# A change to a kernel

A Trainium2 kernel in raw Bass for eight cores. Each change is traced through the code before it is run; then its result is given, and at the end why.

## The inputs

From the reference program:

~~~python
D_MODEL = 1024
BATCH = 1
SEQ = 512
DEPTH = 2
Q_BLOCK = 128
SB_HEADS = 8
SB_HEAD_DIM = 64
MLA_HEADS = 8
MLA_NOPE_DIM = 64
MLA_ROPE_DIM = 32
MLA_V_DIM = 64
MLA_Q_RANK = 768
MLA_KV_RANK = 256
ROPE_THETA = 10000.0
CONV_WIDTH = D_MODEL
CONV_K = 3
D_FF = 2816
LN_EPS = 1e-5
RMS_EPS = 1e-6
DEEPNORM_ALPHA = (2 * DEPTH) ** 0.25
DEEPNORM_BETA = (8 * DEPTH) ** -0.25
N_EVEN = (DEPTH + 1) // 2
N_ODD = DEPTH // 2
SB_WIDTH = SB_HEADS * SB_HEAD_DIM
MLA_WIDTH = MLA_HEADS * MLA_V_DIM
MIX_IN_SPLITS = (SB_WIDTH, 2 * SB_WIDTH, 3 * SB_WIDTH,
                 3 * SB_WIDTH + MLA_Q_RANK, 3 * SB_WIDTH + MLA_Q_RANK + MLA_KV_RANK)
MIX_IN_WIDTH = 3 * SB_WIDTH + MLA_Q_RANK + MLA_KV_RANK + MLA_ROPE_DIM
kernel_name = "hybrid_stickbreak_mla_shortconv_macaron"
_drawn_inputs = setup_inputs
def setup_inputs(seed: int = 0) -> dict:
    key = jax.random.key(seed)
    ks = jax.random.split(key, 16)
    n = lambda k, shape: jax.random.normal(k, shape, jnp.float32)
    mix_out_in = SB_WIDTH + MLA_WIDTH
    return {
        "x": n(ks[0], (BATCH, SEQ, D_MODEL)),
        "ln_g": 1.0 + 0.02 * n(ks[1], (DEPTH, 3, D_MODEL)),
        "ln_b": 0.02 * n(ks[2], (DEPTH, 3, D_MODEL)),
        "ffn_w_gate": _dense(ks[3], (DEPTH, 2, D_MODEL, D_FF), D_MODEL),
        "ffn_w_up": _dense(ks[4], (DEPTH, 2, D_MODEL, D_FF), D_MODEL),
        "ffn_w_down": _dense(ks[5], (DEPTH, 2, D_FF, D_MODEL), D_FF, DEEPNORM_BETA),
        "mix_w_in": _dense(ks[6], (N_EVEN, D_MODEL, MIX_IN_WIDTH), D_MODEL),
        "mla_q_norm_g": 1.0 + 0.02 * n(ks[7], (N_EVEN, MLA_Q_RANK)),
        "mla_w_uq": _dense(ks[8], (N_EVEN, MLA_Q_RANK, MLA_HEADS * (MLA_NOPE_DIM + MLA_ROPE_DIM)), MLA_Q_RANK),
        "mla_kv_norm_g": 1.0 + 0.02 * n(ks[9], (N_EVEN, MLA_KV_RANK)),
        "mla_w_ukv": _dense(ks[10], (N_EVEN, MLA_KV_RANK, MLA_HEADS * (MLA_NOPE_DIM + MLA_V_DIM)), MLA_KV_RANK),
        "mix_w_out": _dense(ks[11], (N_EVEN, mix_out_in, D_MODEL), mix_out_in, DEEPNORM_BETA),
        "conv_w_in": _dense(ks[12], (N_ODD, D_MODEL, 3 * CONV_WIDTH), D_MODEL),
        "conv_w": _dense(ks[13], (N_ODD, CONV_K, CONV_WIDTH), CONV_K),
        "conv_w_out": _dense(ks[14], (N_ODD, CONV_WIDTH, D_MODEL), CONV_WIDTH, DEEPNORM_BETA),
    }
def setup_inputs(seed=0):
    import zlib
    import numpy as np
    out = dict(_drawn_inputs(seed))
    spreads = {}
    factors = {'mla_q_norm_g': 8.0, 'mla_kv_norm_g': 8.0}
    for name, (base, spread) in spreads.items():
        noise = np.random.default_rng([zlib.crc32(name.encode()), seed]).standard_normal(out[name].shape)
        drawn = base * np.exp(spread * noise) if base else spread * noise
        out[name] = __import__('jax').numpy.asarray(drawn.astype(out[name].dtype))
    for name, factor in factors.items():
        out[name] = (out[name] * factor).astype(out[name].dtype)
    return out
~~~

## The kernel

This version passes the check below. Parts that the changes do not touch are left out, as marked.

~~~python
from contextlib import ExitStack
import numpy as np
import concourse.bass as bass
from concourse import mybir
F32 = mybir.dt.float32
F32R = mybir.dt.float32r
ALU = mybir.AluOpType
ACT = mybir.ActivationFunctionType
AX = mybir.AxisListType
CORES = 8
P = 128
S = 512
D = 1024
F = 2816
KT = D // P
TT = S // P
FT = F // P
HALF = D // 2
OWN = S // CORES
HALO = 2
R = OWN + HALO
UNIT = 2048
SLOTS = 3
CHUNK = 256
CHUNKS = F // CHUNK
ALPHA = 4.0 ** 0.25
LN_EPS = 1e-5
RMS_EPS = 1e-6
SB_W = 512
HEADS = 8
# ... lines 31 to 40 left out
GROUP = HEADS // 2
# ... lines 42 to 52 left out
U_UKV = U_VSB + 2
# ... lines 54 to 56 left out
U_CONV = U_FFN3 + 3 * CHUNKS
U_COUT = U_CONV + 12
U_FFN4 = U_COUT + 4
UNITS = U_FFN4 + 3 * CHUNKS
WIDTH = [UNIT] * UNITS
for _u in list(range(U_CQ, U_QSB)) + list(range(U_UQ, U_KSB)):
    WIDTH[_u] = 2 * Q_RANK
for _u in range(U_CKV, U_UQ):
    WIDTH[_u] = 4 * CKV
# ... lines 66 to 93 stand in the diff
C_TRI, C_ONES, C_OWN_ROWS, C_REST_COLS, C_TRI_OWN = (C_MIXER + P * n for n in range(5))
C_KEEP = C_MIXER + 5 * P
C_PEN = C_KEEP + TT * R
# ... lines 97 to 100 left out
def ffn_units(base):
    a, b, d = [], [], []
    for i in range(CHUNKS):
        a.append(base + (2 * i if i < 2 else 3 * i - 1))
        b.append(a[i] + 1)
        d.append(base + (3 * i + 4 if i < CHUNKS - 1 else 3 * CHUNKS - 1))
    return a, b, d
POOL_UNITS = {0: [U_CQ + 3, U_QSB + 1], 1: [U_OUT + 2, U_OUT + 3, U_FFN2]}
POOL_LO = [u for units in POOL_UNITS.values() for u in units]
def build_trunk(nc, x, stream, ln_g, ln_b, q_norm_g, kv_norm_g, taps_in, consts, out):
    with ExitStack() as ctx:
        at = [16512]
        def place(name, shape, dt, offset=None):
            size = int(np.prod(shape[1:])) * 4
            if offset is None:
                offset = at[0]
                at[0] += size + -size % 32
# ... lines 118 to 123 stand in the diff
        cst_at = at[0]
        cst = place("cst", [P, C_COLS], F32)
        qg = place("qg", [P, Q_RANK], F32)
# ... lines 127 to 143 left out
        xn = place("xn", [P, TT, D], F32)
        h = place("h", [P, FT, S], F32)
        left_at = at[0]
        left_hi = [place(f"left_hi{s}", [P, 2, S], F32R) for s in range(2)]
        left_lo = [place(f"left_lo{s}", [P, 2, S], F32R) for s in range(2)]
        tail_at = at[0]
        gs = place("gs", [P, 2, S], F32)
        more_left_at = left_at + 8448
        tail_at = more_left_at + 4 * UNIT
        KB = 1024
# ... lines 154 to 173 left out
        more_at = [z0 + 8 * KB * n for n in range(4)] + [spare_at, spare_at + 8 * KB, more_left_at, cst_at + 4 * C_MIXER]
        xo_hi = place("xo_hi", [P, KT, R], F32R, left_at)
        xo_lo = place("xo_lo", [P, KT, R], F32R, left_at + 2112)
        mixT_hi = place("mixT_hi", [P, KT, R], F32R, left_at)
        mixT_lo = place("mixT_lo", [P, KT, R], F32R, left_at + 2112)
        hT_hi = [place(f"hT_hi{n}", [P, 2, R], F32R, left_at + 4224 + 544 * n) for n in range(2)]
        hT_lo = [place(f"hT_lo{n}", [P, 2, R], F32R, left_at + 5312 + 544 * n) for n in range(2)]
        cqT_hi = place("cqT_hi", [P, QK, R], F32R, left_at + 10624)
        cqT_lo = place("cqT_lo", [P, QK, R], F32R, left_at + 12224)
        h_nat = [place(f"h_nat{n}", [P, CHUNK], F32, tail_at + KB * n) for n in range(2)]
        g_nat = place("g_nat", [P, CHUNK], F32, tail_at + 2 * KB)
        u_nat = place("u_nat", [P, SB_W], F32, tail_at)
        c_nat = place("c_nat", [P, SB_W], F32, tail_at + 2 * KB)
# ... lines 187 to 202 stand in the diff
        keep = cst[:, C_KEEP:C_KEEP + TT * R].rearrange("p (t q) -> p t q", t=TT)
        penalty = cst[:, C_PEN:C_PEN + TT * R].rearrange("p (t q) -> p t q", t=TT)
        causal = cst[0:R, C_CAUSAL:C_CAUSAL + S]
# ... lines 206 to 214 left out
        raw_full = [sem(f"raw_full{s}") for s in range(RAW_SLOTS)]
        gb_full = sem("gb_full")
        out_stored = sem("out_stored")
        w_hi_done = sem("w_hi_done")
        w_lo_done = sem("w_lo_done")
        pool_lo_done = sem("pool_lo_done")
        unit_done = sem("unit_done")
        y_done = sem("y_done")
        turned = sem("turned")
        xT_hi_done = sem("xT_hi_done")
        xT_ready = sem("xT_ready")
# ... lines 226 to 280 left out
        mix_hi_done = sem("mix_hi_done")
        mix_ready = sem("mix_ready")
        g_done = sem("g_done")
        ho_done = sem("ho_done")
        ho_turned = sem("ho_turned")
        hT_hi_done = sem("hT_hi_done")
        hT_ready = sem("hT_ready")
        c_copied = sem("c_copied")
# ... lines 289 to 298 stand in the diff
                return y_done, 2 * TT + 2 * n
            return unit_done, u + 1 - sum(last < u for last in STAGE_LAST)
        def lo_done(u):
            if u in POOL_LO:
# ... lines 303 to 309 stand in the diff
        SPARE_BANK = 0
        KSB_BANKS = (2, 3, 7, 6)
        MLA_S_BANKS, MLA_T_BANKS, PV_BANKS = (0, 1), (3, 6), (4, 5)
        CONV_TURN_BANKS = ((3, 6), (7, 0))
        ROWS = {1: R, 2: R, 3: R, 4: OWN, 5: OWN}
# ... lines 315 to 321 stand in the diff
                    more[4]: (q_turned, 1), more[5]: (mla_pv_done, GROUP), more[6]: done(U_UQ + 2),
                    more[7]: (max_ready, HEADS)}
            def load_unit(u):
# ... lines 325 to 335 stand in the diff
                sp.dma_start(xn[:, t, :], x[t * P:(t + 1) * P, :]).then_inc(x_in[t], 16)
            sp.dma_start(ident, consts[:, C_IDENT:C_IDENT + P]).then_inc(ident_in, 16)
            for t in range(TT):
                load_x(t)
            for cut, part in zip(FIRST_CUTS, first_in):
                sp.dma_start(raw[0][:, cut], stream[0, :, cut]).then_inc(part, 16)
            load_unit(1)
            load_unit(2)
            sp.dma_start(cst[:, P:C_COLS], consts[:, P:C_COLS]).then_inc(consts_in, 16)
            sp.dma_start(taps[:], taps_in).then_inc(consts_in, 16)
            for u in range(SLOTS, UNITS):
                load_unit(u)
            for half in range(2):
                cut = slice(half * HALF, (half + 1) * HALF)
                sp.wait_ge(x_done, TT + 2 * 4 + half + 1)
                sp.dma_start(out[:, cut], xn[0:OWN, 0, cut]).then_inc(out_stored, 16)
            sp.wait_ge(out_stored, 32)
        @block.tensor
        def _(pe):
            def product3(dst, left, right, first, last, **more):
                pe.matmul(dst, left[0], right[0], start=first, stop=False, **more)
# ... lines 357 to 366 stand in the diff
                for kt in range(KT):
                    mm = pe.transpose(ps[:, 2 * t + kt // 4, (kt % 4) * P:(kt % 4 + 1) * P],
                                      xn[:, t, kt * P:(kt + 1) * P], ident)
# ... lines 370 to 388 left out
            for i in range(CHUNKS):
                for n, (read, last) in enumerate(((silu_done, silu_done), (h_done, h_done))):
# ... lines 391 to 395 left out
                    hi, lo = words(u, KT)
# ... lines 397 to 406 left out
            def project_down(u, t, half, f, first, last):
                j = u - U_DOWN
                hi, lo = (w[:, f, half * HALF:(half + 1) * HALF] for w in words(u, 2))
# ... lines 410 to 448 left out
            def rank_units(u0, n_units, left, between=None):
                kts = 2 * n_units
                for u in range(u0, u0 + n_units):
                    wait_unit(u)
                    hi, lo = words(u, 2)
# ... lines 454 to 461 left out
            def wide_units(u0, bank, left, halves_ready=None):
                for u in (u0, u0 + 1):
# ... lines 464 to 466 left out
                    hi, lo = words(u, 4)
# ... lines 468 to 534 left out
            def cumulate(g):
                pe.wait_ge(stick_ready, g + 1)
                for i in range(TT):
                    if i == 0:
                        parts = [(0, C_TRI_OWN)] + [(j, C_REST_COLS) for j in range(1, TT)]
                    else:
                        parts = [(0, C_OWN_ROWS), (i, C_TRI)] + [(j, C_ONES) for j in range(i + 1, TT)]
# ... lines 542 to 553 left out
            def values(u, tiles):
                hi, lo = words(u, 4)
# ... lines 556 to 578 left out
            hi, lo = words(U_UKV, 4)
# ... lines 580 to 617 left out
            def out_unit(u0, y, left, u, last):
                wait_unit(u)
                hi, lo = words(u, 2)
                for half in range(2):
                    cut = slice(half * HALF, (half + 1) * HALF)
                    for k in range(2):
                        kt = 2 * (u - u0) + k
                        mm = own_product(y[half], HALF, left(kt), (hi[:, k, cut], lo[:, k, cut]), kt == 0,
                                         last and k == 1)
                    if last:
                        mm.then_inc(y_done, 1)
                if not last:
                    mm.then_inc(unit_done, 1)
# ... lines 631 to 636 left out
            pe.wait_ge(mix_ready, 2)
# ... lines 638 to 640 left out
            pe.wait_ge(mix_ready, 4)
# ... lines 642 to 649 left out
            pe.wait_ge(mix_ready, 6)
            out_unit(U_OUT, Y_BANKS[1], mix_left, U_OUT + 2, False)
            pe.wait_ge(mix_ready, 8)
# ... lines 653 to 660 stand in the diff
                for _ in range(n):
                    pe.matmul(ps[:, SPARE_BANK, 0:P], ident, ident, start=True, stop=True)
# ... lines 663 to 678 stand in the diff
                    pe.wait_ge(ho_done, CHUNKS * nth + i + 1)
                    for f in range(2):
                        mm = pe.transpose(ps[:, 2 + i % 2, f * rows_n:(f + 1) * rows_n],
                                          h_nat[i % 2][0:rows_n, f * P:(f + 1) * P], ident[0:rows_n, 0:rows_n])
                    mm.then_inc(ho_turned, 1)
                def down(i):
                    u, last = d[i], i == CHUNKS - 1
                    wait_unit(u)
                    pe.wait_ge(hT_ready, CHUNKS * nth + i + 1)
                    hi, lo = words(u, 2)
                    for half in range(2):
                        cut = slice(half * HALF, (half + 1) * HALF)
                        for f in range(2):
                            mm = own_product(Y_BANKS[k][half], HALF, h_left(i, f), (hi[:, f, cut], lo[:, f, cut]),
                                             i == 0 and f == 0, last and f == 1)
                        if last:
                            mm.then_inc(y_done, 1)
                    if not last:
                        mm.then_inc(unit_done, 1)
                for i in range(CHUNKS + 1):
                    if i < CHUNKS:
                        if i >= 2:
                            pe.wait_ge(ho_done, CHUNKS * nth + i - 1)
# ... lines 702 to 706 left out
                    if i < CHUNKS:
                        if i == 0:
                            own_ready(k, 1)
# ... lines 710 to 720 stand in the diff
                    mm = pe.matmul(ps[:, bank, m * R:(m + 1) * R], src[0:R, m * P:(m + 1) * P], halo_first,
                                   start=True, stop=True)
                mm.then_inc(ub_turned, 1)
            for j in range(2):
                for n, read in enumerate((c_copied, u_done, b_copied)):
                    if j == 1:
                        pe.wait_ge(read, 1)
                    wide_units(U_CONV + 6 * j + 2 * n, n, xo_left,
                               (lambda half: own_ready(4, half)) if j == n == 0 else None)
                    if j == 1 and n == 0:
# ... lines 731 to 744 stand in the diff
            def step(inst):
# ... lines 746 to 760 stand in the diff
                    act.activation(xT_hi[:, 4 * half:4 * half + 4, t * P:(t + 1) * P],
# ... lines 762 to 778 stand in the diff
                    act.wait_ge(*done(U_DOWN + j - 2))
                act.activation(left_hi[j % 2][:], h[:, 2 * j:2 * j + 2, :], ACT.Copy).then_inc(left_hi_done, 1)
            for t in range(TT):
                turn_hi(t, t)
            for cut, part, signal in zip(FIRST_CUTS, first_in, (first_hi_done, w_hi_done)):
                act.wait_ge(part, 16)
                act.activation(w_hi[0][:, cut], raw[0][:, cut], ACT.Copy).then_inc(signal, 1)
            split_hi(1)
            split_hi(2)
            for i in range(CHUNKS):
                for c in range(2):
                    act.wait_ge(*((half_done, 2 * i + 1) if c == 0 else done(2 * i)))
                    if i >= 1:
                        act.wait_ge(h_done, 2 * (i - 1) + c + 1)
                    act.activation(gs[:, c, :], ps[:, 4 * (i % 2) + c, :], ACT.Silu).then_inc(silu_done, 1)
# ... lines 794 to 888 left out
            def mla_turned_copy(n):
# ... lines 890 to 892 left out
                act.activation(pT[n // PAIR % 2][:, :, n % PAIR, :],
                               ps[:, MLA_T_BANKS[n % 2], 0:TT * R].rearrange("p (t q) -> p t q", t=TT),
                               ACT.Copy).then_inc(pT_copied, 1)
# ... lines 896 to 906 left out
            act.wait_ge(mla_pv_done, GROUP)
# ... lines 908 to 910 left out
            def own_ffn(k, base, nth):
                a, b, d = ffn_units(base)
# ... lines 913 to 971 stand in the diff
                split_hi(u + 1 + SLOTS)
                act.wait_ge(*done(u + 1))
                if j == 1:
                    act.wait_ge(u_done, 1)
                act.activation(c_nat[0:R, :], ps[0:R, 0, :], ACT.Copy).then_inc(c_copied, 1)
                split_hi(u + 2 + SLOTS)
# ... lines 978 to 998 stand in the diff
            def step(inst):
                inst.then_inc(dve_step, 1)
                steps[0] += 1
# ... lines 1002 to 1012 stand in the diff
                    dve.wait_ge(xT_hi_done, 2 * m + half + 1)
                    k4 = slice(4 * half, 4 * half + 4)
                    dve.tensor_tensor(xT_lo[:, k4, t * P:(t + 1) * P],
# ... lines 1016 to 1028 stand in the diff
                return [slice(half * HALF, (half + 1) * HALF) for half in range(2)]
            def norm_stats(n, rows_n, t, banks, scale, stage):
# ... lines 1031 to 1043 stand in the diff
                step(dve.bn_aggr(mean_var[rows_, :], stats[rows_, :, :].rearrange("p a b -> p (a b)")))
                settle()
                dve.tensor_scalar(veps[rows_, :], mean_var[rows_, 1:2], LN_EPS / scale ** 2, None,
                                  ALU.add).then_inc(var_ready, 1)
            def norm_apply(n, rows_n, t, stage):
                rows_ = slice(0, rows_n)
                dve.wait_ge(gb_full, 32 * (stage + 1))
                for cut in halves() if stage else [slice(0, D)]:
# ... lines 1052 to 1055 left out
                    dve.scalar_tensor_tensor(xn[rows_, t, cut], xn[rows_, t, cut], rstd[rows_, :], gb[rows_, 1, cut],
                                             ALU.mult, ALU.add).then_inc(x_done, 1)
            def close_own(k, scale):
                norm_stats(TT + k - 1, ROWS[k], 0, Y_BANKS[k], scale, k)
                norm_apply(TT + k - 1, ROWS[k], 0, k)
            def left_low(j):
                dve.wait_ge(left_hi_done, j + 1)
                dve.tensor_tensor(left_lo[j % 2][:], h[:, 2 * j:2 * j + 2, :], left_hi[j % 2][:],
                                  ALU.subtract).then_inc(left_ready, 1)
# ... lines 1065 to 1103 left out
            def root_mean(col, n_cols, width, scale):
                rows_ = slice(0, R if col == 0 else P)
# ... lines 1106 to 1222 left out
            def mla_norm(n):
# ... lines 1224 to 1227 left out
                dve.tensor_scalar(p, p, p_sum[0:R, n:n + 1], None, ALU.mult).then_inc(p_ready, 1)
# ... lines 1229 to 1238 left out
            mix_pairs_low(GROUP, 1)
            close_own(1, 1.0)
            def own_ffn(k, base, nth):
# ... lines 1242 to 1295 stand in the diff
            turn_own_lo(2, U_FFN3 + 1)
            split_lo(U_FFN3 + 2)
            own_ffn(3, U_FFN3, 1)
            turn_own_lo(3, U_CONV + 1)
            split_lo(U_CONV + 2)
            def conv_half(j):
# ... lines 1302 to 1305 left out
                if j == 1:
                    dve.wait_ge(mix_ready, 8 + 1)
# ... lines 1308 to 1312 left out
                for n in range(1, 3):
                    tap(n, conv_tap)
                    step(dve.tensor_tensor(conv_acc[:], conv_acc[:], conv_tap[:], ALU.add))
# ... lines 1316 to 1327 stand in the diff
                split_lo(u + 1 + SLOTS)
                split_lo(u + 2 + SLOTS)
                dve.wait_ge(c_copied, j + 1)
                dve.wait_ge(*done(u + 3))
                if j == 1:
                    dve.wait_ge(ub_turned, 1)
                dve.tensor_tensor(u_nat[0:R, :], c_nat[0:R, :], ps[0:R, 1, :], ALU.mult).then_inc(u_done, 1)
# ... lines 1335 to 1352 stand in the diff
            pool.dma_start(qg[0:R, :], q_norm_g.partition_broadcast(R)).then_inc(gains_in, 16)
            pool.dma_start(kvg[:], kv_norm_g.partition_broadcast(P)).then_inc(gains_in, 16)
            pool.wait_ge(pool_ready, 1)
            def load_gb(stage, rows_n):
                pool.dma_start(gb[0:rows_n, 0, :], ln_g[stage].partition_broadcast(rows_n)).then_inc(gb_full, 16)
                pool.dma_start(gb[0:rows_n, 1, :], ln_b[stage].partition_broadcast(rows_n)).then_inc(gb_full, 16)
# ... lines 1359 to 1362 left out
                pool.tensor_tensor(rstd[0:rows_n, :], veps[0:rows_n, :], half_neg[0:rows_n, :],
                                   ALU.pow).then_inc(rstd_ready, 1)
            load_gb(0, P)
# ... lines 1366 to 1372 stand in the diff
                    subtract(U_CQ + 3)
                root(t, P)
            subtract(U_QSB + 1)
            for n, (rows_n, cols) in enumerate(((R, slice(0, 1)), (P, slice(1, 1 + TT)))):
                pool.wait_ge(mean_ready, n + 1)
                for c in range(cols.start, cols.stop):
                    inst = pool.tensor_tensor(rms[0:rows_n, c:c + 1], mean_sq[0:rows_n, c:c + 1], half_neg[0:rows_n, :],
# ... lines 1380 to 1384 left out
            for k in range(1, 6):
                if k == 1:
                    pool.wait_ge(*done(U_UKV))
# ... lines 1388 to 1394 left out
    place = core * OWN + np.concatenate([np.arange(OWN), np.arange(-HALO, 0), np.arange(OWN, S - HALO)])
# ... lines 1396 to 1418 left out
def weight_stream(w):
# ... lines 1420 to 1426 left out
    gate, up, down = w["ffn_w_gate"], w["ffn_w_up"], w["ffn_w_down"]
    for i in range(CHUNKS):
        cut = slice(i * CHUNK, (i + 1) * CHUNK)
# ... lines 1430 to 1432 left out
    for base, layer, n in ((U_FFN2, 0, 1), (U_FFN3, 1, 0), (U_FFN4, 1, 1)):
# ... lines 1434 to 1453 left out
    for j in range(2):
        for n, part in enumerate((1, 2, 0)):
            at = part * D + j * SB_W
# ... lines 1457 to 1459 left out
def kernel(**inputs):
# ... lines 1461 to 1473 left out
    for core in range(CORES):
# ... lines 1475 to 1479 left out
    args = [nc.dram_tensor(n, maps[0][n].shape, F32, kind="ExternalInput").ap() for n in order]
    args.append(nc.dram_tensor("trunk_out", (OWN, D), F32, kind="ExternalOutput").ap())
# ... lines 1482 to 1484 left out
~~~

## The check

Each version is built for the chip and then run in the instruction-level simulator with its race detector on. The run must end, and the outputs must be finite and agree with the reference within bounds. A version can fail by a data race, a semaphore race, a deadlock, NaN or inf, wrong values, a read of memory that it has not written, or a refusal by the build. The simulator fills memory that was never written with NaN and refuses most reads of bytes that still belong to an earlier tile. The race detector takes semaphore waits and drains, with what follows from them, as order. Queue order serves between TensorE's matmuls and transposes, except in the row-tile case below; on another engine it does not order a compute instruction's write after an earlier compute instruction's read, whatever the distance. It also counts as data races, when nothing orders them, two engines on one PSUM bank and 32-partition quadrant, reads included; two matmuls from different row tiles of one tiling mode into one bank and quadrant; and two Pool instructions in which different Q7 cores both read or both write the same 16 partitions, the cores being counted from each operand's start partition. A wait on an engine's compute instruction covers its earlier compute instructions. Most reads of SBUF or PSUM bytes last written under another tensor's name are refused, padding included.

## Change 1, to the kernel above

~~~diff
--- before.py
+++ after.py
@@ -66,28 +66,30 @@
 STAGE_LAST = (U_CQ - 1, U_FFN2 - 1, U_FFN3 - 1, U_CONV - 1, U_FFN4 - 1, UNITS - 1)
 BLOCKS = 5
 MORE = 8
-MORE_W = 2
 BLOCK0, MORE0 = SLOTS, SLOTS + BLOCKS
-RAW_SLOTS = SLOTS + BLOCKS + MORE
+FREED0 = SLOTS + BLOCKS + MORE
+RAW_SLOTS = FREED0 + 2 * SLOTS
 U_BLOCKS = U_CQ + SLOTS
 def raw_slots():
-    block, more = range(BLOCK0, MORE0), range(MORE0, RAW_SLOTS)
+    block, more = range(BLOCK0, MORE0), range(MORE0, FREED0)
     slot = [u % SLOTS for u in range(U_BLOCKS)]
     slot += list(block)
     slot += [0, 1, 2, block[1], block[4], more[6], 0, 1, 2, block[4], more[6], 0, more[4], 1, 2, more[2], more[3],
              block[0], more[0], more[1], block[1], block[2], more[6], block[3], 0, more[4], more[7], more[5], block[4]]
     def by_age(slots):
         return sorted(slots, key=lambda s: max(u for u in range(len(slot)) if slot[u] == s))
-    ring, start = by_age(range(RAW_SLOTS)), len(slot)
-    while len(slot) < U_FFN4:
+    ring, start = by_age(range(FREED0)), len(slot)
+    while len(slot) < U_COUT:
         slot.append(ring[(len(slot) - start) % len(ring)])
-    ring = by_age(s for s in range(RAW_SLOTS) if not MORE0 <= s < MORE0 + 2 * MORE_W)
+    free = {s: max(u for u in range(len(slot)) if slot[u] == s) - 1.5 for s in range(FREED0)}
+    free.update({FREED0 + n: U_COUT - SLOTS + n // 2 + 0.5 for n in range(2 * SLOTS)})
     while len(slot) < UNITS:
-        slot.append(ring[(len(slot) - U_FFN4) % len(ring)])
+        s = min(free, key=lambda n: (free[n], n))
+        free[s] = len(slot) + 0.5
+        slot.append(s)
     return slot, [slot[1:u + 1].count(slot[u]) for u in range(UNITS)]
 RAW_SLOT, RAW_FILL = raw_slots()
-W_SLOT = [u % SLOTS if u < U_FFN4 else (u - U_FFN4) % (SLOTS + MORE_W) for u in range(UNITS)]
-W_BEFORE = [max((v for v in range(u) if W_SLOT[v] == W_SLOT[u]), default=None) for u in range(UNITS)]
+W_BEFORE = [u - SLOTS if u >= SLOTS else None for u in range(U_COUT)]
 C_IDENT = 0
 C_HALO_FIRST = P
 C_MIXER = C_HALO_FIRST + R + -(P + R) % 8
@@ -118,6 +120,7 @@
             return nc.alloc_sbuf_tensor_at(name, shape, dt, offset=offset)
         def sem(name):
             return ctx.enter_context(nc.semaphore(name))
+        w_at = at[0]
         w_hi = [place(f"w_hi{s}", [P, UNIT], F32R) for s in range(SLOTS)]
         w_lo = [place(f"w_lo{s}", [P, UNIT], F32R) for s in range(SLOTS)]
         raw = [place(f"raw{s}", [P, UNIT], F32) for s in range(SLOTS)]
@@ -187,16 +190,13 @@
         conv_tap = place("conv_tap", [P, GROUP, OWN], F32, tail_at + 2 * KB)
         b_nat = place("b_nat", [P, SB_W], F32, tail_at + 4 * KB)
         conv_acc = place("conv_acc", [P, GROUP, OWN], F32, tail_at + 6 * KB)
-        xo_pair = place("xo_pair", [P, KT, 2 * OWN], F32R, left_at)
-        mix_pair = place("mix_pair", [P, KT, 2 * OWN], F32R, left_at + 4224)
-        hT_pair = [place(f"hT_pair{n}", [P, 2, 2 * OWN], F32R, left_at + 4224 + KB * n) for n in range(2)]
-        low_nat = place("low_nat", [P, 2 * CHUNK], F32, tail_at + 3 * KB)
-        gu_nat = place("gu_nat", [P, 2 * CHUNK], F32, tail_at + 5 * KB)
-        y_low = place("y_low", [P, D], F32, tail_at)
+        xo_own = place("xo_own", [P, KT, OWN], F32, left_at)
+        mix_own = place("mix_own", [P, KT, OWN], F32, left_at + 4224)
+        hT_own = [place(f"hT_own{n}", [P, 2, OWN], F32, left_at + 4224 + 512 * n) for n in range(2)]
+        y_high = place("y_high", [P, HALF], F32, tail_at)
         raw += [place(f"raw_block{n}", [P, UNIT], F32, block_at + 8 * KB * n) for n in range(BLOCKS)]
         raw += [place(f"raw_more{n}", [P, UNIT], F32, more_at[n]) for n in range(MORE)]
-        w_hi += [place(f"w_hi{SLOTS + n}", [P, UNIT], F32R, more_at[2 * n]) for n in range(MORE_W)]
-        w_lo += [place(f"w_lo{SLOTS + n}", [P, UNIT], F32R, more_at[2 * n + 1]) for n in range(MORE_W)]
+        raw += [place(f"raw_freed{n}", [P, UNIT], F32, w_at + 8 * KB * (n % 2 * SLOTS + n // 2)) for n in range(2 * SLOTS)]
         ps = ctx.enter_context(nc.psum_tensor("ps", [P, 8, 512], F32))
         ps_flat = ps[:].rearrange("p b n -> p (b n)")
         ident = cst[:, C_IDENT:C_IDENT + P]
@@ -289,10 +289,7 @@
         b_copied = sem("b_copied")
         u_done = sem("u_done")
         ub_turned = sem("ub_turned")
-        low_copied = sem("low_copied")
-        gu_done = sem("gu_done")
-        y_low_copied = sem("y_low_copied")
-        conv_done = sem("conv_done")
+        y_high_copied = sem("y_high_copied")
         def done(u):
             if u in STAGE_LAST:
                 n = STAGE_LAST.index(u)
@@ -303,7 +300,7 @@
                 return pool_lo_done, POOL_LO.index(u) + 1
             return w_lo_done, u + 1 - sum(v < u for v in POOL_LO)
         def words(u, parts):
-            return [w[W_SLOT[u]][:, 0:WIDTH[u]].rearrange("p (k n) -> p k n", k=parts) for w in (w_hi, w_lo)]
+            return [w[u % SLOTS][:, 0:WIDTH[u]].rearrange("p (k n) -> p k n", k=parts) for w in (w_hi, w_lo)]
         OWN_FFNS = (U_FFN2, U_FFN3, U_FFN4)
         Y_BANKS = {1: (2, 7), 2: (4, 5), 3: (4, 5), 4: (4, 5), 5: (4, 5)}
         TURN_BANK = 6
@@ -315,7 +312,7 @@
         block = ctx.enter_context(nc.Block())
         @block.sync
         def _(sp):
-            block, more = range(BLOCK0, MORE0), range(MORE0, RAW_SLOTS)
+            block, more = range(BLOCK0, MORE0), range(MORE0, FREED0)
             room = {block[0]: (z_done, 2), block[1]: (sb_pv_done, 2), block[2]: (s_done, GROUP),
                     block[3]: (s_done, HEADS), block[4]: (mla_pv_done, GROUP), more[0]: (sb_pv_done, 2),
                     more[1]: (sb_pv_done, 2), more[2]: done(U_VSB + 1), more[3]: done(U_VSB + 1),
@@ -325,11 +322,13 @@
                 s = RAW_SLOT[u]
                 before = [v for v in range(u) if RAW_SLOT[v] == s]
                 if before:
-                    sp.wait_ge(*lo_done(before[-1]))
+                    sp.wait_ge(*(lo_done(before[-1]) if before[-1] < U_COUT else done(before[-1])))
+                elif s >= FREED0:
+                    sp.wait_ge(*done(U_COUT - SLOTS + (s - FREED0) // 2))
                 first = U_UQ + 3 if s == more[6] else U_OUT + 2
                 if u >= first and s in room and RAW_SLOT.index(s, first) == u:
                     sp.wait_ge(*room[s])
-                elif s >= BLOCK0 and not before:
+                elif BLOCK0 <= s < FREED0 and not before:
                     sp.wait_ge(left_ready, 2 * (s - BLOCK0) + 3)
                 sp.dma_start(raw[s][:, 0:WIDTH[u]], stream[u, :, 0:WIDTH[u]]).then_inc(raw_full[s], 16)
             def load_x(t):
@@ -357,10 +356,14 @@
                 pe.matmul(dst, left[0], right[1], start=False, stop=False, **more)
                 return pe.matmul(dst, left[1], right[0], start=False, stop=last, **more)
             def own_product(bank, n, left, right, first, last):
-                if len(left) == 2:
-                    return product3(ps[0:R, bank, 0:n], left, right, first, last)
-                pe.matmul(ps[:, bank, 0:n], left[0], right[0], start=first, stop=False)
-                return pe.matmul(ps[:, bank, 0:n], left[0], right[1], start=False, stop=last)
+                return product3(ps[0:R, bank, 0:n], left, right, first, last)
+            def own_half(half, bank, n, left, right, first, last):
+                rows_h = slice(half * OWN, (half + 1) * OWN)
+                return pe.matmul(ps[rows_h, bank, 0:n], left, right, start=first, stop=last,
+                                 tile_position=(0, half * OWN), skip_group_check=True)
+            def wait_raw(u, parts):
+                pe.wait_ge(raw_full[RAW_SLOT[u]], 16 * RAW_FILL[u])
+                return raw[RAW_SLOT[u]][:].rearrange("p (k n) -> p k n", k=parts)
             def wait_unit(u):
                 pe.wait_ge(*lo_done(u))
             def turn_tile(m, t):
@@ -653,8 +656,6 @@
             out_unit(U_OUT, Y_BANKS[1], mix_left, U_OUT + 3, True)
             def xo_left(kt):
                 return xo_hi[:, kt, :], xo_lo[:, kt, :]
-            def pair_left(kt):
-                return (mix_pair[:, kt, :],)
             def own_ready(k, half):
                 pe.wait_ge(xT_ready, 4 * TT + 2 * (k - 2) + half + 1)
             def keep_clock(n):
@@ -663,16 +664,14 @@
             def own_ffn(k, base, nth):
                 a, b, d = ffn_units(base)
                 rows_n = ROWS[k]
-                def x_left(kt):
-                    return xo_left(kt) if k < 5 else (xo_pair[:, kt, :],)
                 def h_left(i, f):
-                    return (hT_hi[i % 2][:, f, :], hT_lo[i % 2][:, f, :]) if k < 5 else (hT_pair[i % 2][:, f, :],)
+                    return hT_hi[i % 2][:, f, :], hT_lo[i % 2][:, f, :]
                 def gate_up(u, i, k0):
                     wait_unit(u)
                     hi, lo = words(u, 4)
                     for q in range(4):
                         kt = k0 + q
-                        mm = own_product(i % 2, 2 * CHUNK, x_left(kt), (hi[:, q, :], lo[:, q, :]), kt == 0,
+                        mm = own_product(i % 2, 2 * CHUNK, xo_left(kt), (hi[:, q, :], lo[:, q, :]), kt == 0,
                                          kt == KT - 1)
                     mm.then_inc(unit_done, 1)
                 def turn_hidden(i):
@@ -710,11 +709,65 @@
                         gate_up(b[i], i, 4)
                     if i >= 1:
                         down(i - 1)
+            def last_ffn():
+                a, b, d = ffn_units(U_FFN4)
+                def gate_up(u, i, k0):
+                    w = wait_raw(u, 4)
+                    for q in range(4):
+                        kt = k0 + q
+                        for n in range(2):
+                            mm = own_half(n, i % 2, CHUNK, xo_own[:, kt, :], w[:, q, n * CHUNK:(n + 1) * CHUNK],
+                                          kt == 0, kt == KT - 1)
+                    mm.then_inc(unit_done, 1)
+                def turn_hidden(i):
+                    pe.wait_ge(ho_done, 2 * CHUNKS + i + 1)
+                    for f in range(2):
+                        mm = pe.transpose(ps[:, 2 + i % 2, f * OWN:(f + 1) * OWN],
+                                          h_nat[i % 2][0:OWN, f * P:(f + 1) * P], ident[0:OWN, 0:OWN])
+                    mm.then_inc(ho_turned, 1)
+                def down(i):
+                    last = i == CHUNKS - 1
+                    w = wait_raw(d[i], 2)
+                    pe.wait_ge(hT_ready, 2 * CHUNKS + i + 1)
+                    for f in range(2):
+                        for half in range(2):
+                            mm = own_half(half, Y_BANKS[5][half], HALF, hT_own[i % 2][:, f, :],
+                                          w[:, f, half * HALF:(half + 1) * HALF], i == 0 and f == 0, last and f == 1)
+                            if last and f == 1:
+                                mm.then_inc(y_done, 1)
+                    if not last:
+                        mm.then_inc(unit_done, 1)
+                for i in range(CHUNKS + 1):
+                    if i < CHUNKS:
+                        if i >= 2:
+                            pe.wait_ge(ho_done, 2 * CHUNKS + i - 1)
+                        if i == 0:
+                            own_ready(5, 0)
+                        gate_up(a[i], i, 0)
+                    if i >= 1:
+                        turn_hidden(i - 1)
+                    if i < CHUNKS:
+                        if i == 0:
+                            own_ready(5, 1)
+                        gate_up(b[i], i, 4)
+                    if i >= 1:
+                        down(i - 1)
             turn_own(1)
             own_ffn(2, U_FFN2, 0)
             turn_own(2)
             own_ffn(3, U_FFN3, 1)
             turn_own(3)
+            def conv_out(u):
+                w, last = wait_raw(u, 2), u == U_FFN4 - 1
+                for k in range(2):
+                    kt = 2 * (u - U_COUT) + k
+                    for half in range(2):
+                        mm = own_half(half, Y_BANKS[4][half], HALF, mix_own[:, kt, :],
+                                      w[:, k, half * HALF:(half + 1) * HALF], kt == 0, kt == KT - 1)
+                        if kt == KT - 1:
+                            mm.then_inc(y_done, 1)
+                if not last:
+                    mm.then_inc(unit_done, 1)
             def turn_conv(src, ready, bank, j):
                 pe.wait_ge(ready, j + 1)
                 for m in range(GROUP):
@@ -731,14 +784,14 @@
                         turn_conv(b_nat, b_copied, CONV_TURN_BANKS[0][1], 0)
                 turn_conv(u_nat, u_done, CONV_TURN_BANKS[j][0], j)
             pe.wait_ge(mix_ready, 8 + 1)
-            out_unit(U_COUT, Y_BANKS[4], pair_left, U_COUT, False)
+            conv_out(U_COUT)
             turn_conv(b_nat, b_copied, CONV_TURN_BANKS[1][1], 1)
-            out_unit(U_COUT, Y_BANKS[4], pair_left, U_COUT + 1, False)
+            conv_out(U_COUT + 1)
             pe.wait_ge(mix_ready, 8 + 2)
-            out_unit(U_COUT, Y_BANKS[4], pair_left, U_COUT + 2, False)
-            out_unit(U_COUT, Y_BANKS[4], pair_left, U_COUT + 3, True)
+            conv_out(U_COUT + 2)
+            conv_out(U_COUT + 3)
             turn_own(4)
-            own_ffn(5, U_FFN4, 2)
+            last_ffn()
         @block.scalar
         def _(act):
             steps = [0]
@@ -746,15 +799,13 @@
                 inst.then_inc(act_step, 1)
                 steps[0] += 1
             def split_hi(u):
-                if u >= UNITS:
+                if u >= U_COUT:
                     return
                 s = RAW_SLOT[u]
                 act.wait_ge(raw_full[s], 16 * RAW_FILL[u])
                 if W_BEFORE[u] is not None:
                     act.wait_ge(*done(W_BEFORE[u]))
-                elif u >= SLOTS:
-                    act.wait_ge(*lo_done(U_FFN4 - 1))
-                act.activation(w_hi[W_SLOT[u]][:, 0:WIDTH[u]], raw[s][:, 0:WIDTH[u]], ACT.Copy).then_inc(w_hi_done, 1)
+                act.activation(w_hi[u % SLOTS][:, 0:WIDTH[u]], raw[s][:, 0:WIDTH[u]], ACT.Copy).then_inc(w_hi_done, 1)
             def turn_hi(m, t):
                 for half in range(2):
                     act.wait_ge(turned, 2 * m + half + 1)
@@ -762,17 +813,15 @@
                                    ps[:, 2 * t + half, :].rearrange("p (k n) -> p k n", k=4),
                                    ACT.Copy).then_inc(xT_hi_done, 1)
             def turn_own_hi(k):
-                dst = xo_hi[:] if k < 4 else xo_pair[:, :, 0:OWN]
+                dst, signal = (xo_hi, xT_hi_done) if k < 4 else (xo_own, xT_ready)
                 for half in range(2):
                     act.wait_ge(turned, 4 * TT + 2 * (k - 1) + half + 1)
                     act.activation(dst[:, 4 * half:4 * half + 4, :],
                                    ps[:, TURN_BANK + half, 0:4 * ROWS[k]].rearrange("p (k n) -> p k n", k=4),
-                                   ACT.Copy).then_inc(xT_hi_done, 1)
-            def copy_low(k):
-                for half in range(2):
-                    act.wait_ge(y_done, 2 * TT + 2 * (k - 1) + half + 1)
-                    act.activation(y_low[0:OWN, half * HALF:(half + 1) * HALF], ps[OWN:P, Y_BANKS[k][half], :],
-                                   ACT.Copy).then_inc(y_low_copied, 1)
+                                   ACT.Copy).then_inc(signal, 1)
+            def copy_high(k):
+                act.wait_ge(y_done, 2 * TT + 2 * (k - 1) + 2)
+                act.activation(y_high[0:OWN, :], ps[OWN:P, Y_BANKS[k][1], :], ACT.Copy).then_inc(y_high_copied, 1)
             def left_high(j):
                 act.wait_ge(h_done, 2 * j + 2)
                 if j >= 2:
@@ -913,59 +962,27 @@
                 rows_n = ROWS[k]
                 def hidden_hi(i):
                     act.wait_ge(ho_turned, CHUNKS * nth + i + 1)
-                    act.activation(hT_hi[i % 2][:] if k < 5 else hT_pair[i % 2][:, :, 0:OWN],
-                                   ps[:, 2 + i % 2, 0:2 * rows_n].rearrange("p (f q) -> p f q", f=2),
+                    act.activation(hT_hi[i % 2][:], ps[:, 2 + i % 2, 0:2 * rows_n].rearrange("p (f q) -> p f q", f=2),
                                    ACT.Copy).then_inc(hT_hi_done, 1)
                 def silu(i):
-                    gate = ps[0:rows_n, i % 2, 0:CHUNK]
-                    if k == 5:
-                        act.wait_ge(gu_done, i + 1)
-                        gate = gu_nat[0:OWN, 0:CHUNK]
-                    act.activation(g_nat[0:rows_n, :], gate, ACT.Silu).then_inc(g_done, 1)
-                def gate_copies(i):
                     act.wait_ge(*done(b[i]))
-                    if k == 5:
-                        act.activation(low_nat[0:OWN, :], ps[OWN:P, i % 2, :], ACT.Copy).then_inc(low_copied, 1)
-                    else:
-                        silu(i)
-                ahead = SLOTS if k < 5 else SLOTS + MORE_W
-                for u in range(base + SLOTS + 1, base + ahead):
-                    split_hi(u)
+                    act.activation(g_nat[0:rows_n, :], ps[0:rows_n, i % 2, 0:CHUNK], ACT.Silu).then_inc(g_done, 1)
                 for i in range(CHUNKS):
                     if i >= 1:
                         hidden_hi(i - 1)
-                    if k < 5:
-                        split_hi(a[i] + ahead)
-                        gate_copies(i)
-                        split_hi(b[i] + ahead)
-                    elif i == 0:
-                        split_hi(a[0] + ahead)
-                        gate_copies(i)
-                        silu(i)
-                    else:
-                        split_hi(a[i] + ahead if i > 1 else b[0] + ahead)
-                        gate_copies(i)
-                        if i == CHUNKS - 2:
-                            silu(i)
-                        split_hi(b[i] + ahead if i > 1 else a[1] + ahead)
-                        if i != CHUNKS - 2:
-                            silu(i)
-                        if i == 1:
-                            split_hi(b[1] + ahead)
+                    split_hi(a[i] + SLOTS)
+                    silu(i)
+                    split_hi(b[i] + SLOTS)
                     if 1 <= i < CHUNKS - 1:
-                        split_hi(d[i - 1] + ahead)
+                        split_hi(d[i - 1] + SLOTS)
                 hidden_hi(CHUNKS - 1)
-                split_hi(d[CHUNKS - 2] + ahead)
-                split_hi(d[CHUNKS - 1] + ahead)
+                split_hi(d[CHUNKS - 2] + SLOTS)
+                split_hi(d[CHUNKS - 1] + SLOTS)
             turn_own_hi(1)
             own_ffn(2, U_FFN2, 0)
             turn_own_hi(2)
             own_ffn(3, U_FFN3, 1)
             turn_own_hi(3)
-            def conv_mix_hi(j):
-                act.wait_ge(conv_done, j + 1)
-                act.activation(mix_pair[:, GROUP * j:GROUP * (j + 1), 0:OWN], conv_acc[:],
-                               ACT.Copy).then_inc(mix_hi_done, 1)
             for j in range(2):
                 u = U_CONV + 6 * j
                 split_hi(u + SLOTS)
@@ -978,21 +995,17 @@
                 split_hi(u + 3 + SLOTS)
                 split_hi(u + 4 + SLOTS)
                 if j == 1:
-                    conv_mix_hi(0)
                     act.wait_ge(ub_turned, 2)
                 act.wait_ge(*done(u + 5))
                 act.activation(b_nat[0:R, :], ps[0:R, 2, :], ACT.Copy).then_inc(b_copied, 1)
                 split_hi(u + 5 + SLOTS)
-            split_hi(U_COUT + SLOTS)
-            conv_mix_hi(1)
-            split_hi(U_COUT + 1 + SLOTS)
-            copy_low(4)
-            split_hi(U_COUT + 2 + SLOTS)
-            split_hi(U_COUT + 3 + SLOTS)
-            split_hi(U_FFN4 + SLOTS)
+            copy_high(4)
             turn_own_hi(4)
-            own_ffn(5, U_FFN4, 2)
-            copy_low(5)
+            for i in range(CHUNKS):
+                b = ffn_units(U_FFN4)[1]
+                act.wait_ge(*done(b[i]))
+                act.activation(g_nat[OWN:P, :], ps[0:OWN, i % 2, 0:CHUNK], ACT.Silu).then_inc(g_done, 1)
+            copy_high(5)
         @block.vector
         def _(dve):
             steps = [0]
@@ -1002,11 +1015,11 @@
             def settle():
                 dve.wait_ge(dve_step, steps[0])
             def split_lo(u):
-                if u >= UNITS or u in POOL_LO:
+                if u >= U_COUT or u in POOL_LO:
                     return
                 dve.wait_ge(w_hi_done, u + 1)
                 cut = slice(0, WIDTH[u])
-                dve.tensor_tensor(w_lo[W_SLOT[u]][:, cut], raw[RAW_SLOT[u]][:, cut], w_hi[W_SLOT[u]][:, cut],
+                dve.tensor_tensor(w_lo[u % SLOTS][:, cut], raw[RAW_SLOT[u]][:, cut], w_hi[u % SLOTS][:, cut],
                                   ALU.subtract).then_inc(w_lo_done, 1)
             def turn_lo(m, t):
                 for half in range(2):
@@ -1016,13 +1029,12 @@
                                       ps[:, 2 * t + half, :].rearrange("p (k n) -> p k n", k=4),
                                       xT_hi[:, k4, t * P:(t + 1) * P], ALU.subtract).then_inc(xT_ready, 1)
             def turn_own_lo(k, u):
-                hi, lo = (xo_hi[:], xo_lo[:]) if k < 4 else (xo_pair[:, :, 0:OWN], xo_pair[:, :, OWN:2 * OWN])
                 for half in range(2):
                     dve.wait_ge(xT_hi_done, 4 * TT + 2 * (k - 1) + half + 1)
                     k4 = slice(4 * half, 4 * half + 4)
-                    dve.tensor_tensor(lo[:, k4, :],
+                    dve.tensor_tensor(xo_lo[:, k4, :],
                                       ps[:, TURN_BANK + half, 0:4 * ROWS[k]].rearrange("p (k n) -> p k n", k=4),
-                                      hi[:, k4, :], ALU.subtract).then_inc(xT_ready, 1)
+                                      xo_hi[:, k4, :], ALU.subtract).then_inc(xT_ready, 1)
                     if half == 0:
                         split_lo(u)
             def halves():
@@ -1031,13 +1043,14 @@
                 rows_ = slice(0, rows_n)
                 y0 = 2 * t if stage == 0 else 2 * TT + 2 * (stage - 1)
                 for half, cut in enumerate(halves()):
-                    dve.wait_ge(y_done, y0 + half + 1)
-                    step(dve.scalar_tensor_tensor(xn[rows_, t, cut], xn[rows_, t, cut], ALPHA / scale,
-                                                  ps[rows_, banks[half], :], ALU.mult, ALU.add))
-                    if stage >= 4:
-                        dve.wait_ge(y_low_copied, 2 * (stage - 4) + half + 1)
-                        settle()
-                        step(dve.tensor_tensor(xn[rows_, t, cut], xn[rows_, t, cut], y_low[rows_, cut], ALU.add))
+                    y = ps[rows_, banks[half], :]
+                    if stage >= 4 and half == 1:
+                        dve.wait_ge(y_high_copied, stage - 3)
+                        y = y_high[rows_, :]
+                    else:
+                        dve.wait_ge(y_done, y0 + half + 1)
+                    step(dve.scalar_tensor_tensor(xn[rows_, t, cut], xn[rows_, t, cut], ALPHA / scale, y,
+                                                  ALU.mult, ALU.add))
                     settle()
                     step(dve.bn_stats(stats[rows_, half, :], xn[rows_, t, cut]))
                 settle()
@@ -1242,54 +1255,36 @@
                 a, b, d = ffn_units(base)
                 rows_n = ROWS[k]
                 def hidden_lo(i):
-                    hi, lo = hT_hi[i % 2][:], hT_lo[i % 2][:]
-                    if k == 5:
-                        hi, lo = hT_pair[i % 2][:, :, 0:OWN], hT_pair[i % 2][:, :, OWN:2 * OWN]
                     dve.wait_ge(hT_hi_done, CHUNKS * nth + i + 1)
-                    dve.tensor_tensor(lo, ps[:, 2 + i % 2, 0:2 * rows_n].rearrange("p (f q) -> p f q", f=2), hi,
-                                      ALU.subtract).then_inc(hT_ready, 1)
-                def add_halves(i):
-                    dve.wait_ge(low_copied, i + 1)
-                    dve.tensor_tensor(gu_nat[0:OWN, :], ps[0:OWN, i % 2, :], low_nat[0:OWN, :],
-                                      ALU.add).then_inc(gu_done, 1)
-                def gate(i):
-                    up = ps[0:rows_n, i % 2, CHUNK:2 * CHUNK]
-                    if k == 5:
-                        dve.wait_ge(gu_done, i + 1)
-                        up = gu_nat[0:OWN, CHUNK:2 * CHUNK]
-                    dve.wait_ge(g_done, CHUNKS * nth + i + 1)
-                    dve.tensor_tensor(h_nat[i % 2][0:rows_n, :], g_nat[0:rows_n, :], up, ALU.mult).then_inc(ho_done, 1)
-                ahead = SLOTS if k < 5 else SLOTS + MORE_W
-                for u in range(base + SLOTS, base + ahead):
-                    split_lo(u)
+                    dve.tensor_tensor(hT_lo[i % 2][:], ps[:, 2 + i % 2, 0:2 * rows_n].rearrange("p (f q) -> p f q", f=2),
+                                      hT_hi[i % 2][:], ALU.subtract).then_inc(hT_ready, 1)
                 for i in range(CHUNKS):
                     if i >= 1:
                         hidden_lo(i - 1)
-                    if k < 5:
-                        split_lo(a[i] + ahead)
-                    if k == 5:
-                        if i >= 2:
-                            split_lo(a[i] + ahead - 1)
-                        add_halves(i)
-                        if i == 1:
-                            split_lo(b[0] + ahead)
-                        gate(i)
-                        if i == 0:
-                            split_lo(a[0] + ahead)
-                        else:
-                            split_lo(a[i] + ahead)
-                            split_lo(b[i] + ahead)
-                    elif i < CHUNKS - 1:
-                        gate(i)
-                        split_lo(b[i] + ahead)
-                    else:
-                        gate(i)
-                    if k < 5 and 1 <= i < CHUNKS - 1:
-                        split_lo(d[i - 1] + ahead)
+                    split_lo(a[i] + SLOTS)
+                    dve.wait_ge(g_done, CHUNKS * nth + i + 1)
+                    dve.tensor_tensor(h_nat[i % 2][0:rows_n, :], g_nat[0:rows_n, :],
+                                      ps[0:rows_n, i % 2, CHUNK:2 * CHUNK], ALU.mult).then_inc(ho_done, 1)
+                    if i < CHUNKS - 1:
+                        split_lo(b[i] + SLOTS)
+                    if 1 <= i < CHUNKS - 1:
+                        split_lo(d[i - 1] + SLOTS)
                 hidden_lo(CHUNKS - 1)
-                if k < 5:
-                    split_lo(b[CHUNKS - 1] + ahead)
+                split_lo(b[CHUNKS - 1] + SLOTS)
                 close_own(k, 0.5)
+            def last_ffn():
+                def turned_copy(i):
+                    dve.wait_ge(ho_turned, 2 * CHUNKS + i + 1)
+                    dve.tensor_copy(hT_own[i % 2][:], ps[:, 2 + i % 2, 0:2 * OWN].rearrange("p (f q) -> p f q",
+                                                                                          f=2)).then_inc(hT_ready, 1)
+                for i in range(CHUNKS):
+                    if i >= 1:
+                        turned_copy(i - 1)
+                    dve.wait_ge(g_done, 2 * CHUNKS + i + 1)
+                    dve.tensor_tensor(h_nat[i % 2][0:OWN, :], g_nat[OWN:P, :], ps[OWN:P, i % 2, 0:CHUNK],
+                                      ALU.mult).then_inc(ho_done, 1)
+                turned_copy(CHUNKS - 1)
+                close_own(5, 0.5)
             turn_own_lo(1, U_FFN2 + 1)
             split_lo(U_FFN2 + 2)
             own_ffn(2, U_FFN2, 0)
@@ -1316,12 +1311,8 @@
                     settle()
                 gate = ps[:, b_bank, 0:GW].rearrange("p (m q) -> p m q", m=GROUP)[:, :, HALO:R]
                 dve.wait_ge(ub_turned, 2 * j + 2)
-                dve.tensor_tensor(conv_acc[:], conv_acc[:], gate, ALU.mult).then_inc(conv_done, 1)
-            def conv_lo(j):
-                cut = slice(GROUP * j, GROUP * (j + 1))
-                dve.wait_ge(mix_hi_done, 8 + j + 1)
-                dve.tensor_tensor(mix_pair[:, cut, OWN:2 * OWN], conv_acc[:], mix_pair[:, cut, 0:OWN],
-                                  ALU.subtract).then_inc(mix_ready, 1)
+                dve.tensor_tensor(mix_own[:, GROUP * j:GROUP * (j + 1), :], conv_acc[:], gate,
+                                  ALU.mult).then_inc(mix_ready, 1)
             for j in range(2):
                 u = U_CONV + 6 * j
                 split_lo(u + SLOTS)
@@ -1335,18 +1326,11 @@
                 if j == 1:
                     conv_half(0)
                 split_lo(u + 3 + SLOTS)
-                if j == 1:
-                    conv_lo(0)
                 split_lo(u + 4 + SLOTS)
                 split_lo(u + 5 + SLOTS)
             conv_half(1)
-            conv_lo(1)
-            split_lo(U_COUT + SLOTS)
-            split_lo(U_COUT + 1 + SLOTS)
             close_own(4, 1.0)
-            turn_own_lo(4, U_FFN4 + 1)
-            split_lo(U_FFN4 + 2)
-            own_ffn(5, U_FFN4, 2)
+            last_ffn()
         @block.gpsimd
         def _(pool):
             pool.memset(half_neg[:], -0.5).then_inc(pool_ready, 1)
@@ -1366,7 +1350,7 @@
             def subtract(u):
                 pool.wait_ge(w_hi_done, u + 1)
                 cut = slice(0, WIDTH[u])
-                pool.tensor_tensor(w_lo[W_SLOT[u]][:, cut], raw[RAW_SLOT[u]][:, cut], w_hi[W_SLOT[u]][:, cut],
+                pool.tensor_tensor(w_lo[u % SLOTS][:, cut], raw[RAW_SLOT[u]][:, cut], w_hi[u % SLOTS][:, cut],
                                    ALU.subtract).then_inc(pool_lo_done, 1)
             for t in range(TT):
                 if t == TT - 1:
~~~

### Trace

**Step 1, the hunks in order.**
- `raw_slots`: six new ring slots, `FREED0` upward. From `U_COUT` on, the slot choice goes by the `free` dictionary. `W_SLOT` goes; `W_BEFORE` stops at `U_COUT`.
- `w_at = at[0]` is taken before the weight buffers.
- `xo_own`, `mix_own`, `hT_own`, `y_high` replace the pair tiles. `raw_freed` is laid over `w_hi`/`w_lo`.
- Semaphores: `y_high_copied` in; `low_copied`, `gu_done`, `y_low_copied`, `conv_done` out.
- `words` uses `u % SLOTS`.
- Sync: `load_unit` waits `done` for units from `U_COUT`, and a new wait for first uses of freed slots.
- PE: `own_half`, `wait_raw`, `last_ffn`, `conv_out`; fp32 words, column tiles 0 and 64, banks 0, 1, 4, 5.
- ACT: no splits from `U_COUT`; `copy_high`; `turn_own_hi(4)` increments `xT_ready`.
- DVE: `norm_stats` takes `y_high` for half 1; the gate product goes straight to `mix_own`; `last_ffn`.
- Pool: `u % SLOTS` indexing only.

**Step 2, column tiles.** `own_half` writes `ps[rows_h, bank, 0:n]` with rows 0:64 or 64:128 and `tile_position=(0, half * OWN)`. Does the second `start` clear the first half's bits? The Trainium skill's PSUM page says a first matmul clears one bank over only the quadrants it writes, and groups in different quadrants are independent. Half 0 covers quadrants 0 and 1, half 1 covers 2 and 3. The row tile is 0 for both. Operands are F32 on both sides (`xo_own`, `mix_own`, `hT_own`, `raw`). The suspicion is answered.

**Step 3, `xT_ready` from two engines.** PE waits `4 * TT + 2 * (k - 2) + half + 1`; for k = 5 this is 23 and 24. DVE supplies up to 22 (k = 3), and PE has waited for 22 before the conv units. ACT's increments follow `turned`, hence PE. Only ACT can bring 23 and 24.

**Step 4, the last FFN's loop.**
- i = 0: unit a into bank 0, then b, then ACT waits `done(b[0])`, reads rows 0:64, writes `g_nat[OWN:P]`. DVE waits `g_done` 23, reads `g_nat[OWN:P]` and `ps[OWN:P, 0]`, writes `h_nat[0][0:OWN]`. One PSUM input, one SBUF input: legal.
- i = 5: PE waits `ho_done` 22 + 4 = 26, so chunk 3 of bank 1 is consumed. Before b[5] it runs `turn_hidden(4)`, which waits 27, so `g_nat` is read before ACT rewrites it.
- i = 10: `turn_hidden(10)` and `down(10)` come in trip 11, with y_done +1 per half.

`hT_own[i % 2]` is rewritten for i only after `ho_turned` for i, which follows `down(i - 2)` on PE. These orders are sound.

**Step 5, `y_high`.** It lies at `tail_at`, over `u_nat` and `h_nat`. `copy_high(4)` waits the second `y_done` of the stage, after PE's reads of `u_nat`. DVE waits `y_high_copied` 1 and then 2 before reading, and `settle()` follows the read before `h_nat` is rewritten. Closed by those waits.

**Step 6, the freed weight buffers.** The placing is `w_at + 8 * KB * (n % 2 * SLOTS + n // 2)`. The list order is w_hi 0, 1, 2, then w_lo 0, 1, 2, each 8 KiB, so `raw_freed[2m]` is `w_hi[m]` and `raw_freed[2m+1]` is `w_lo[m]`. The wait for first use is `done(U_COUT - SLOTS + (s - FREED0) // 2)`, that is `done(U_COUT - 3 + m)`. Is unit `U_COUT - 3 + m` the last user of slot m? `words` gives it slot `(U_COUT - 3 + m) % 3`, which equals m only if `U_COUT` is a multiple of 3.

**Step 7, the value of `U_COUT`.** Some definitions are left out, so the weights and printed uses are counted. The first FFN has 22 gate and up units (`done(2 * i)` per chunk) and 11 down units: `U_CQ` = 33. CQ is 1024 x 768 at width 1536: 4 units. QSB is 2. CKV has 8 k-tiles at 4 a unit: 2. UQ is 768 x 768 at width 1536: 3. KSB and VSB are 2 each (`U_UKV = U_VSB + 2`). UKV is 256 x 1024: 1. OUT is 1024 x 1024: 4. The sum is 20, so `U_FFN2` = 53. Then 33 + 33 give `U_CONV` = 119, `U_COUT` = 131, `U_FFN4` = 135, `UNITS` = 168. 131 mod 3 is 2.

So the units before `U_COUT` sit thus: 128 in slot 2, 129 in slot 0, 130 in slot 1. Freed pair 0 (`w_hi[0]`, `w_lo[0]`) waits for 128, yet 129 is what uses slot 0. Pair 1 waits for 129, yet 130 uses slot 1. Pair 2 waits for 130, after 128, which is safe.

**Step 8, whether the loads can come early.** The list in `raw_slots` ends at 36 + 5 + 29 = 70 units; from 70 to 130 the 16-slot ring turns, so the last units of the old slots are 115 to 130, with keys 113.5 to 128.5. Units 131 to 145 take keys 113.5 to 127.5. At 128.5 three slots tie, the lower index first: unit 146 gets the slot of 130, unit 147 gets `FREED0` (`w_hi[0]`), 148 gets `FREED0 + 1` (`w_lo[0]`), 149 and 150 get pair 1.

On sync, loads 131 to 146 wait only `lo_done` of units 115 to 130. `split_lo(130)` is DVE's `split_lo(u + 2 + SLOTS)` with u = 125, which precedes its wait for `done(128)`. No `room` wait falls here, since those belong to a slot's first use from unit `first` on. Load 147 therefore issues once `unit_done` covers 128.

**Step 9, PE at that moment.** With j = 1, n = 2, `wide_units(U_CONV + 10, 2, xo_left)` reads `words(129, 4)`, that is `w_hi[0]` and `w_lo[0]`. Its `b_copied` wait of 1 was met long before. Nothing orders those matmuls before the DMA into `raw_freed0`; `done(128)` precedes them. Loads 149 and 150 repeat this against unit 130 in slot 1.

**Step 10, weighing.** Column tiles, shared `xT_ready`, `y_high` and the last FFN hold. The freed-slot wait is off by one unit for pairs 0 and 1 by the reckoned `U_COUT` of 131. The missing order exists on every schedule, so the detector should report a DMA write against PE's weight reads; the remaining doubt is the unseen unit constants. The forecast is a data race.

Verdict before the run: it fails with a data race (chance of passing: 6 in 100).

### Result

The version failed with a data race.

~~~text
RaceCondition: Single-core race (core 0)
WRITE(raw_freed0_144) without proper synchronization with prior op READ(w_hi0_49) which is PE instruction #3341, but this WRITE is only synchronized with PE instructions through #3338. The current op is SDMA packets on HWDGE queue of SP (qSPDynamicHW) engines 0,1,2,3,4,5,6,7,8,9,10,11,12,13,14,15 (#155 on engine 0).
Prior Instruction I-4179 :  PE Matmult out=[dt.float32@ps_set+1024:[[4096, 66], [1, 512]]] in=[dt.float32r@w_hi0_49_set:[[2048, 128], [1, 512]], dt.float32r@xo_lo_109_set:[[528, 128], [1, 66]]] start_tensor_calc=False stop_tensor_calc=False tile_size=(128, 128) tile_position=(0, 0) 
Current Instruction I-458 :  SP DMACopy wait:S[unit_done]>=125 out=[dt.float32@raw_freed0_144_set:[[2048, 128], [1, 2048]]] in=[dt.float32@stream_set+38535168:[[2048, 128], [1, 2048]]] queue=qSPDynamicHW mode=Copy oob_is_err=True cce_op=AluOpType.bypass single_packet=False ant_dge_precooked=True  update:S[raw_full16]+=16
  Fi
~~~

## Trying a fix

Steps 6 to 9 found this fault. `stream_set+38535168` is unit 147, `unit_done>=125` is `done(128)`, and the unordered read of `w_hi0_49` belongs to unit 129. Each freed pair can cover the weight slot of its awaited unit; placing it there leaves waits and ages true.

~~~diff
--- before.py
+++ after.py
@@ -197,5 +197,6 @@
         raw += [place(f"raw_block{n}", [P, UNIT], F32, block_at + 8 * KB * n) for n in range(BLOCKS)]
         raw += [place(f"raw_more{n}", [P, UNIT], F32, more_at[n]) for n in range(MORE)]
-        raw += [place(f"raw_freed{n}", [P, UNIT], F32, w_at + 8 * KB * (n % 2 * SLOTS + n // 2)) for n in range(2 * SLOTS)]
+        raw += [place(f"raw_freed{n}", [P, UNIT], F32, w_at + 8 * KB * (n % 2 * SLOTS + (U_COUT + n // 2) % SLOTS))
+                for n in range(2 * SLOTS)]
         ps = ctx.enter_context(nc.psum_tensor("ps", [P, 8, 512], F32))
         ps_flat = ps[:].rearrange("p b n -> p (b n)")
~~~

With `U_COUT` at 131, pairs 0, 1 and 2 now lie over weight slots 2, 0 and 1, whose last units are 128, 129 and 130, exactly the awaited ones. All six buffers stay distinct, and no wait or count changes, so no new deadlock arises. The first race may have hidden another in the column tiles or the last FFN, but their printed orders hold; left-out lines keep some doubt. Chance of passing: 86 in 100.

The patched version passed the check.

The run confirms that with this placement every order the detector checks holds, the column tiles and the last FFN included; the patched version was not run on a chip. The patch cures the fault: each awaited unit is now the last user of the buffers under its pair. It adds no wait and gives up no part of the change. The one line also mends pair 1, which no message named.

## Why change 1 failed

The rule, which comes from the check and the message, is that a DMA write into a reused buffer must be ordered, by semaphore waits or drains and what follows from them, after every earlier compute read of the buffer. Before change 1 no raw tile lay over the first three buffers of `w_hi` and `w_lo`, and ACT refilled those `w_hi` buffers behind `done(W_BEFORE[u])`. The two further pairs did share addresses with `raw_more0` to `raw_more3`, but no unit from `U_FFN4` on was loaded into those raw slots, and ACT's first write there waited for `lo_done(U_FFN4 - 1)`.

A chip would be exposed too: engines are unsynchronised except by semaphores (the Trainium skill's overview), so the DMA may replace weights still being read. Not run.

The trace in hindsight. The forecast was right, by the right cause. Steps 6 to 9 decided it, and they hold.

Step 3 is inexact in one place: PE's waits for 21 and 22 are the `own_ready(4, half)` handed to the first `wide_units` call, so they fall inside that call and not before the conv units. They still come before 23 and 24, so its conclusion stands.

Step 7 rebuilt constants from left-out lines; the result confirms it through the stream offset and the awaited count. Step 9's second race, loads 149 and 150 against unit 130, was not named by the message. By the code the failing version has it, and the patched version removes it: pair 1 still waits for `done(129)`, but now lies over slot 0, whose last user is unit 129, while slot 1 goes to pair 2, which waits for `done(130)`.

The patched version keeps the column tiles, `y_high` and the shared `xT_ready`, so for those the result shows only a simulator pass.

To carry over. When a change lays new tiles over a ring's buffers and waits for the ring's last user, compute that user for each slot from the indexing rule (`u % SLOTS`) with the real unit total. Counting back from the end gives the last user of slot m at once only when the total is a multiple of the number of slots. Otherwise the placing of the tiles can be rotated by the total, as here, or the awaited units can be chosen slot by slot.
